# A change to a kernel

A Trainium2 kernel in raw Bass. Each change is traced through the code before it is run; then its result is given, and at the end why.

## The inputs

From the reference program:

~~~python
D_MODEL = 1024
BATCH = 1
SEQ = 512
DEPTH = 1
SSD_HEADS = 8
SSD_HEAD_DIM = 64
SSD_D = SSD_HEADS * SSD_HEAD_DIM
SSD_GROUPS = 2
SSD_STATE = 128
SSD_CONV = 4
SSD_CHUNK = 128
SSD_CONV_DIM = SSD_D + 2 * SSD_GROUPS * SSD_STATE
SSD_COLS = SSD_D + SSD_CONV_DIM + SSD_HEADS
RWKV_HEADS = 8
RWKV_HEAD_DIM = 64
RWKV_D = RWKV_HEADS * RWKV_HEAD_DIM
DECAY_LORA = 64
AAA_LORA = 64
GATE_LORA = 128
RWKV_COLS = 3 * RWKV_D + DECAY_LORA + AAA_LORA + GATE_LORA
RWKV_GN_EPS = 64e-5
D_MIX = SSD_D + RWKV_D
D_IN = SSD_COLS + RWKV_COLS
D_FF = 2816
FFN_CONV = 3
NORM_EPS = 1e-6
D_BRANCH = 512
N_BRANCHES = 3
EPS = 1e-6
GMLP_CHUNK = 128
GMLP_GROUPS = 4
GMLP_GDIM = D_BRANCH // GMLP_GROUPS
GLA_HEADS = 4
GLA_DK = D_BRANCH // 2 // GLA_HEADS
GLA_DV = D_BRANCH // GLA_HEADS
GLA_GATE_RANK = 16
GLA_GATE_TAU = 16.0
GLA_CHUNK = 64
DSA_HEADS = 4
DSA_HDIM = D_BRANCH // DSA_HEADS
DSA_IDX_HEADS = 4
DSA_IDX_DIM = 64
DSA_QBLOCK = 128
DSA_TOPK_MAX = 256
N_BUCKETS = 32
N_GROUPS = 4
def setup_inputs(seed=0):
    out = dict(first_inputs(seed))
    for name, value in second_inputs(seed + 1).items():
        if name != "x":
            out[name + "_2"] = value
    return out
def setup_inputs(seed=0):
    import zlib
    import numpy as np
    out = dict(_drawn_inputs(seed))
    spreads = {}
    factors = {'ssd_conv_b': 2.832,
     'rwkv_w2': 8.0,
     'rwkv_a0': 3.484,
     'rwkv_k_k': 3.451,
     'rwkv_ln_w': 3.072,
     'rwkv_ln_b': 6.892,
     'ffn_conv_b': 3.131,
     'b_mod_2': 4.463,
     'g_norm1_2': 3.131,
     'g_norm2_2': 3.572,
     'gmlp_ln_g_2': 8.0,
     'gmlp_ln_b_2': 27.74,
     'gmlp_b_s_2': 7.537,
     'gla_w_gate2_2': 4.394,
     'gla_b_gate_2': 8.0,
     'gla_norm_g_2': 8.0,
     'dsa_qnorm_g_2': 8.0,
     'dsa_knorm_g_2': 8.0,
     'rel_bias_2': 7.124,
     'b_branch_gate_2': 8.0,
     'b_group_2': 33.08,
     'b_router_2': 37.333}
    for name, (base, spread) in spreads.items():
        noise = np.random.default_rng([zlib.crc32(name.encode()), seed]).standard_normal(out[name].shape)
        drawn = base * np.exp(spread * noise) if base else spread * noise
        out[name] = __import__('jax').numpy.asarray(drawn.astype(out[name].dtype))
    for name, factor in factors.items():
        out[name] = (out[name] * factor).astype(out[name].dtype)
    return out
~~~

## The kernel

This version passes the check below. Parts that the changes do not touch are left out, as marked.

~~~python
from contextlib import ExitStack
import numpy as np
import concourse.bass as bass
from concourse import mybir
F32 = mybir.dt.float32
F32R = mybir.dt.float32r
I32 = mybir.dt.int32
ALU = mybir.AluOpType
ACT = mybir.ActivationFunctionType
AX = mybir.AxisListType
T = 512
P = 128
NT = T // P
D = 1024
KT = D // P
UNIT = 2048
CHUNK = UNIT // 2
RING = 2
PADW = 516
D_FF = 2816
NF = D_FF // 256
# ... lines 22 to 37 left out
AU, AV, GQ, GK, GV, GR, MISC, DQ, DK, DV, IQ, IK = 0, 4, 8, 10, 12, 16, 20, 21, 25, 29, 33, 35
# ... lines 39 to 48 left out
SMALL, N_SMALL = layout(
    [("g_pre_mix", KT), ("g_post_mix", KT), ("g_pre_ffn", KT), ("g_post_ffn", KT),
# ... lines 51 to 54 left out
     ("b_route", 20), ("rel_bias", 4), ("ffn_conv", 16 * NF)])
MATS, N_MATS = layout(
    [("wa2", T), ("g2m", T), ("gate2", 256), ("w_s", 4 * P), ("b_s", T), ("w_route", KT * 20 + P - 16)])
# ... lines 58 to 60 left out
def build(nc, units, fixed, x, skew, out):
    ctx = ExitStack()
    with ctx:
# ... lines 64 to 71 left out
        n_arena = 30176
        arena = ctx.enter_context(nc.sbuf_tensor("arena", [P, n_arena], F32))
        arena_at = nc.sbuf_base - 4 * n_arena
        ps = ctx.enter_context(nc.psum_tensor("psum", [P, 8, T], F32))
        sems = {}
        def sem(name):
            if name not in sems:
                sems[name] = ctx.enter_context(nc.semaphore(name))
            return sems[name]
# ... lines 81 to 83 left out
        def S(name, j=0, n=1, rows=P):
            o, _ = SMALL[name]
            return fix[0:rows, S0 + o + j:S0 + o + j + n]
        def M(name, r0=0, r1=P, a=0, b=None):
            o, w = MATS[name]
            return fix[r0:r1, M0 + o + a:M0 + o + (w if b is None else b)]
        def A(off, n=T, r0=0, r1=P):
            assert off + n <= n_arena, (off, n, n_arena)
            return arena[r0:r1, off:off + n]
# ... lines 93 to 100 left out
        def bank_of(what, k=0):
            return place[what, k][0]
        def filled(eng, what, k=0, it=None):
            b, n, per = place[what, k]
            eng.wait_ge(full[b], n + 1 if it is None else it * per + (n + 1))
        def emptied(eng, what, k=0, it=None):
            b, n, per = place[what, k]
            eng.wait_ge(free[b], n + 1 if it is None else it * per + (n + 1))
        def freed(what, k=0):
            return free[place[what, k][0]]
        class Chain:
            def __init__(self, eng, name):
                self.eng, self.sem, self.n, self.it, self.per = eng, sem(name), 0, None, 0
            def link(self, ins):
                self.n += 1
                ins.then_inc(self.sem, 1)
                self.eng.wait_ge(self.sem, self.n if self.it is None else self.it * self.per + self.n)
            def enter(self, it, per):
                self.it, self.per, self.at = it, per, self.n
            def leave(self, times):
                assert self.n - self.at == self.per, (self.n - self.at, self.per)
                self.n = self.at + self.per * times
                self.it = None
        def part(name, off, cols, base=None):
            return nc.alloc_sbuf_tensor_at(name, [P, cols], F32R, offset=(arena_at if base is None else base) + 4 * off)
        class Weights:
            def __init__(self, name, off):
                self.hi, self.lo = part(name + "_hi", off, 2 * CHUNK), part(name + "_lo", off + 2 * CHUNK, 2 * CHUNK)
# ... lines 129 to 134 stand in the diff
                self.his = hi if hi is not None else part(name + "_hi", hi_off, n * T)
                self.los = part(name + "_lo", lo_off, n * T)
            def raw(self, k):
                return A(self.off + k * T)
            def hi(self, k):
                return self.his[:, k * T:(k + 1) * T]
            def lo(self, k):
                return self.los[:, k * T:(k + 1) * T]
        x_hi = part("normed_hi", 0, KT * T, xn_at)
        PROJ = 0
        YM = N_PROJ * PADW
        WK = YM + 8 * T
        def proj(t, r0=0, r1=P, shift=0):
# ... lines 148 to 153 left out
        w_in1 = Weights("w_in1", WK + 4096)
        CONV = WK + 8192
        class MixIn(Tiles):
            def hi(self, k):
                s = (0, 5, 6, 7, 1, 2, 3, 4)[k]
                return self.his[:, s * T:(s + 1) * T]
        class Triple:
            def __init__(self, name, offs):
                self.parts = [[part(f"{name}{i}_{n}", o, CHUNK) for n, o in zip(("hi", "lo"), pair)]
                              for i, pair in enumerate(offs)]
            def slot(self, q):
                hi, lo = self.parts[q % 3]
                return hi[:, :], lo[:, :]
        y1 = MixIn("y1", KT, YM, None, WK + 6144)
        w_out1 = Triple("w_out1", ((2064, 2064 + CHUNK), (9808, 9808 + CHUNK), (WK + 4608, WK + 10240)))
# ... lines 169 to 188 left out
        k_strict, k_incl, k_level0t = [C(name, b=CH) for name in ("strict64", "incl64", "level0t")]
        k_ident, k_level0, k_level5 = [C(name, a=CH) for name in ("strict64", "incl64", "level0t")]
        k_level = [k_level0] + [A(WK + 11264 + i * CH, CH) for i in range(4)] + [k_level5]
        gt_all = xn.rearrange("p a b -> p (a b)")[:, 0:2048].rearrange("p (t h i) -> p t h i", t=NT, h=8)
        h_all = A(PROJ, 2048).rearrange("p (t h i) -> p t h i", t=NT, h=8)
        def rows_of(i):
            return slice(i * CH, (i + 1) * CH)
        def chunks(ap, i):
            return ap.rearrange("p (t i c) -> p t i c", t=NT, i=2)[:, :, i, :]
        TW = PROJ + DT * PADW
        SG = PROJ + ZZ * PADW
        mod_rows = proj(ZZ + 4)[:, 0:256]
        mod_rows2 = [[A(at_ + 256 * j, 256) for j in range(2)] for at_ in (28800, 17920)]
# ... lines 202 to 208 stand in the diff
                self.hi, self.lo = (lambda i: acts.hi(2 * sub + i)), (lambda i: acts.lo(2 * sub + i))
        acts_of = [Pair(0), Pair(1)]
        def at(j, m, k):
            return m * j + k if isinstance(j, int) else j[0] * (2 * m) + (m * j[1] + k)
        def p2(t, r0=0, r1=P):
            return A(t * T, T, r0, r1)
        W2 = 36 * T
        g_VT, g_WS, g_SQ = W2, IQ * T, W2
        l_AT, l_B, l_KT, l_VT = W2, W2 + 2048, GK * T, GV * T
        l_ST = l_B
        lv_E = [tiny[:, m * T:(m + 1) * T] for m in range(2)]
        lv_QK = [fix[:, M0 + m * T:M0 + (m + 1) * T] for m in range(2)]
        one_hot = A(W2 + 3072, 64)
        sq_gla = [A(l_AT + i * T) for i in range(4)]
        sq_qk = A(IK * T)
        d_MA, d_SC, d_LG = W2 + 256, W2 + 1536, W2 + 1536
        d_RL, d_PT = (MISC * T, W2 + 2688), (W2 + 2560, MISC * T)
        d_HK = (AU * T, AU * T + 896, IQ * T, IQ * T + 896)
        d_VT, d_BR = DV * T, (DV + 2) * T
        SQ2 = AU * T
        MG = GQ * T
# ... lines 230 to 236 stand in the diff
        merged2 = Tiles("merged2", KT, MG, None, W2)
        x_row = A(8192, ROW)
        x_rows = A(12288, NT * ROW).rearrange("p (t c) -> p t c", t=NT)
        route_rows = A(16896)
        g_route = A(17408, KT * 32).rearrange("p (k c) -> p k c", k=KT)
        ring_at = ring_base
        res_at = xn_at - 4 * KT * T
        e_hi = [part(f"expert_hi{i}", 0, 4096, b) for i, b in enumerate((arena_at + 4 * 18432, arena_at, res_at))]
        e_lo = [part(f"expert_lo{i}", 0, 4096, b) for i, b in enumerate((xn_at, arena_at + 4 * 26080, arena_at + 4 * 4096))]
        e_raw = [xn.rearrange("p a b -> p (a b)"), A(26080, 4096), A(4096, 4096)]
        e_down = [A(8192, UNIT), A(8192 + UNIT, UNIT), ring[:, 0, :]]
        sel_at = C0 + CONSTS["sel16"][0]
        xt_at = [(sel_at, fix_at), (12288, None), (14336, None)]
        xt_hi = [part(f"rows_hi{i}", o, D, at_) for i, (o, at_) in enumerate(xt_at)]
        xt_lo = [part(f"rows_lo{i}", o + D, D, at_) for i, (o, at_) in enumerate(xt_at)]
# ... lines 252 to 290 left out
        rt_w = [small(16) for _ in range(5)]
        rt_s = [small(4) for _ in range(8)]
# ... lines 293 to 303 left out
        ov, rank, delta = [late(4) for _ in range(3)]
        slot, gid_m, gid, gid_f = late(4).bitcast(I32), late(9), late(3), late(9)
        gid_i = late(9).bitcast(I32)
        rs4, rt_p, rt_e = late(4), late(64), late(16)
        slots = nc.dram_tensor("slots", (NB * P, ROW), F32, kind="Internal").ap()
# ... lines 309 to 311 left out
        def _(pe):
            chunk = [0]
            def mm(o, l, r, start=True, stop=True):
                return nc.tensor.matmul(o, l, r, start=start, stop=stop)
# ... lines 316 to 318 left out
            def open_(what, k, b, it=None, per=0):
                if used[b]:
                    pe.wait_ge(free[b], used[b] if it is None else it * per + used[b])
                place[what, k] = (b, used[b], per)
                used[b] += 1
                return PSB[b]
            def close(last, what, k=0):
                last.then_inc(full[place[what, k][0]], 1)
            def take(weights, it=None, per=0):
                q = chunk[0]
                chunk[0] += 1
                pe.wait_ge(sem("split_ready"), q + 1 if it is None else it * per + (q + 1))
                return weights.slot(q)
            def norm_sum(what, srcs, ones, ready, b=4):
                o = open_(what, 0, b)
                for k, src in enumerate(srcs):
                    pe.wait_ge(*ready(k))
# ... lines 336 to 338 left out
            def token_sums(what, srcs, ready, b=4):
                o = open_(what, 0, b)
                for k, src in enumerate(srcs):
                    pe.wait_ge(*ready(k))
                    for j in range(4):
                        last = mm(o[32 * j:32 * j + 32, 0:P], C("ones", P, 0, 32), src[:, j * P:(j + 1) * P],
                                  k == 0, k == len(srcs) - 1)
                close(last, what)
# ... lines 347 to 353 left out
            def tile_of(w, nk, width, col, rhs, o, first, ready=None):
                hi, lo = [part_.rearrange("p (k c) -> p k c", k=nk) for part_ in w]
                c = slice(col, col + P)
                for k in range(nk):
                    if ready:
                        pe.wait_ge(sem(ready), k + 1)
                    begun = mm(o, hi[:, k, c], rhs.hi(k), k == 0, False)
                    if first and k == 0:
                        begun.then_inc(sem("split_used"), 1)
                    mm(o, lo[:, k, c], rhs.hi(k), False, False)
                    last = mm(o, hi[:, k, c], rhs.lo(k), False, k == nk - 1)
                return last
            def steps_of(w, rhs, o, ks, ready, used=None):
                hi, lo = [part_.rearrange("p (k c) -> p k c", k=KT) for part_ in w]
                for k in ks:
                    pe.wait_ge(sem(ready), k + 1)
                    begun = mm(o, hi[:, k, :], rhs.hi(k), k == 0, False)
                    if k == used:
                        begun.then_inc(sem("split_used"), 1)
# ... lines 373 to 378 stand in the diff
                    o = open_(what, t0, b0 + t0 % nb)
                    close(tile_of(w, KT, P, 0, rhs, o, True, None if i else ready), what, t0)
                    t0 += 1
            def modulation(i):
                if i:
                    emptied(pe, "mod_rows", i - 1)
                    for j in range(2):
                        c = MOD_COLS + 2 * (i - 1) + j
                        last = mm(PSB[7][:, c:c + 1], mod_rows[:, j * P:(j + 1) * P], sel4[:, :])
                    if i == N_MOD1:
                        last.then_inc(sem("mod_ready"), 1)
                        return
                rows_of_unit(i, W_MOD_UNIT + i, 7)
            def rows_of_unit(i, u, b):
                pe.wait_ge(sem(f"weights{u % RING}_loaded"), 16 * (u // RING + 1))
# ... lines 394 to 425 left out
            project("proj", 14, w_in1, in1, ready="xn_ready", left_out=1)
            chunk[0] += 1
# ... lines 428 to 430 left out
            for i in range(3):
                for t in range(NT):
                    last = tr(o[:, (i * NT + t) * 8:(i * NT + t + 1) * 8], ym([0, 5, 2][i], 0, 8)[:, t * P:(t + 1) * P])
                    if i == 0 and t == 0:
                        last.then_inc(sem("split_used"), 1)
# ... lines 436 to 442 left out
            def prepare(m, step, b):
                c = slice(m * P, (m + 1) * P)
                if step == 1:
                    pe.wait_ge(sem("tanh_ready"), 1)
                    close(mm(open_("a_low", m, b), M("wa2", CH, P)[:, c], proj(WA, CH, P)), "a_low", m)
                if step == 2:
                    close(mm(open_("w_low", m, b), M("wa2", 0, CH)[:, c], A(TW, T, 0, CH)), "w_low", m)
# ... lines 450 to 455 left out
                if step == 4:
                    norm_sum(f"sum_bonus{m}", [pr_INV], C("blk64"), lambda _: (sem("bonus_in"), m + 1), b)
# ... lines 458 to 499 left out
            def ssd_sums(g, b):
                token_sums(f"sum_ssd{g}", [proj(XS + 2 * g + i) for i in range(2)],
# ... lines 502 to 664 left out
            def open_mix(t):
                w_mix[t] = take(w_out1)
                if t == 1:
                    pe.wait_ge(sem("mod_added"), 1)
                o_mix[t] = open_("mix", t, (6, 7, 5, 4, 0, 1, 2, 3)[t])
            def mix(t, ks, used=None):
                last = steps_of(w_mix[t], y1, o_mix[t], ks, "y_ready", used)
                if ks[-1] == KT - 1:
                    close(last, "mix", t)
            def gate(m):
                if m == 0:
                    pe.wait_ge(sem("sg_ready"), 1)
                close(mm(open_("gate", m, 1 + m % 3), M("g2m", a=m * P, b=(m + 1) * P), A(SG)), "gate", m)
            for cn in range(1, NC - 1):
# ... lines 679 to 687 left out
                else:
                    if cn == 5:
                        open_mix(0)
                    mix(0, (0,) if cn == 5 else (1,), 0)
            emptied(pe, ("s", NC - 2))
            def sum_y(m):
                emptied(pe, ("rwkv_y", 0), m)
                norm_sum(f"sum_y{m}", [ew(m)], C("blk64"),
                         lambda _: (freed(("rwkv_y", 1), m), place[("rwkv_y", 1), m][1] + 1), 4 + m % 2)
# ... lines 697 to 715 left out
            mix(0, (2, 3))
            sum_y(3)
            open_mix(1)
            mix(1, (0, 1))
# ... lines 720 to 726 left out
            mix(1, (2, 3))
# ... lines 728 to 732 left out
                    for e in range(2):
                        a = 32 * j + 8 * m + 4 * e
                        last = mm(o[rows_of(e), j * P:(j + 1) * P], C("ident", P, a, a + 1).to_broadcast([P, CH]), v_rs[:, 0:P])
                close(last, "y_rs", m)
            open_mix(2)
            mix(2, (0, 1))
            for k in range(4, KT):
                mix(0, (k,))
                mix(1, (k,), KT - 1)
                if k in (5, 6):
                    mix(2, (k - 3,))
            for t in range(2, KT):
# ... lines 745 to 765 stand in the diff
                for m in range(KT):
                    if m % 4 == 0:
                        w = take(w_ff, it, 12)
                    k = (phase, sub, m)
                    o = open_(kind + "_down", k, 4 + m % 4, it, 4)
                    close(tile_of(w, 2, T, m % 4 * P, acts_of[sub], o, m % 4 == 0), kind + "_down", k)
            def gated(kind, n):
                times = (n - 1) // 2
                with pe.Fori(0, times) as it:
                    up(kind, "loop", 1, it)
                    down(kind, "loop", (it, 0), it)
                    up(kind, "loop", 0, it)
                    down(kind, "loop", (it, 1), it)
                for b in range(8):
                    used[b] += (2 if b < 4 else 4) * (times - 1)
                chunk[0] += 12 * (times - 1)
                if n % 2 == 0:
                    up(kind, "last", 1)
                    down(kind, "last", n - 2)
                down(kind, "last", n - 1)
            up("ffn", "first", 0, ready="ffn_in_ready")
            last_columns(0)
            gated("ffn", NF)
            sq8b = [A(F_CMB + k * T) for k in range(KT)]
            sums("sum_post_ffn", sq8b, "sq_post_ffn")
            spread_rs("sum_post_ffn")
            last_rows(1, 0)
# ... lines 793 to 806 stand in the diff
                last = tr(o[:, g * P:(g + 1) * P], M("w_s")[:, g * P:(g + 1) * P])
            close(last, "w_s")
            project("p2", 3, w_in2, in2, 8)
            norm_sum("gmlp_mean", [p2(AV + k) for k in range(4)], C("ones"), lambda k: (free[bank_of("p2", AV + k)], place["p2", AV + k][1] + 1))
            project("p2", 2, w_in2, in2, 14)
            sums("gmlp_var", [A(g_SQ + k * T) for k in range(4)], "sq_gmlp")
            project("p2", 1, w_in2, in2, 18)
            spread_rs("gmlp_var")
            project("p2", 1, w_in2, in2, 22)
            pe.wait_ge(sem("gmlp_v_ready"), 4)
            for t in range(NT):
                o = open_("gmlp_vt", t, 4 + t)
                for k in range(4):
# ... lines 820 to 824 left out
            for g in range(4):
                o = open_("mixed", g, 4 + g)
                for t in range(NT):
                    c = slice(t * P, (t + 1) * P)
                    mm(o[:, c], A(g_VT, 2048)[:, t * T + g * P:t * T + (g + 1) * P], A(g_WS)[:, g * P:(g + 1) * P], True, False)
                    last = mm(o[:, c], C("ones"), M("b_s")[:, g * P:(g + 1) * P], False, True)
# ... lines 831 to 840 left out
            def next_tile(t):
                w = take(w_in2)
                o = open_("p2", t, 5 + t % 2)
                close(tile_of(w, KT, P, 0, in2, o, True), "p2", t)
# ... lines 845 to 910 left out
            for t in range(NT):
                last = tr(o[:, t * P:(t + 1) * P], p2(MISC)[:, t * P:(t + 1) * P])
# ... lines 913 to 917 left out
            def branch_part(n, i, banks):
# ... lines 919 to 922 left out
                if i % 4 < 2:
                    if i % 4 == 0:
                        part_w[0] = take(w_br[n])
                    o = open_(("branch", n), m, bank)
                    close(tile_of(part_w[0], 4, 256, i % 2 * P, ys[n], o, i % 4 == 0), ("branch", n), m)
                else:
                    o = open_(("gates", n), m, bank)
                    close(tile_of(take(w_br[n]), KT, P, 0, in2, o, True), ("gates", n), m)
# ... lines 931 to 976 left out
            for i, (hh, t) in enumerate(pairs):
# ... lines 978 to 986 left out
            for k in range(KT):
                last = mm(o[:, 0:20], mod[:, 24 + k:25 + k].to_broadcast([P, P]), M("w_route")[:, k * 20:(k + 1) * 20],
# ... lines 989 to 998 left out
            for i in range(KT):
                w = take(w_br[2])
                o = open_("mix2", i, i % 4)
                close(tile_of(w, KT, P, 0, merged2, o, True, None if i else "merged_split"), "mix2", i)
# ... lines 1003 to 1049 left out
            def expert_up(s):
# ... lines 1051 to 1054 left out
                hi, lo = [w[s % 3].rearrange("p (u h k c) -> p u h k c", u=2, h=2, k=KT) for w in (e_hi, e_lo)]
                o = open_("expert_up", s, s % 2)
                for k in range(KT):
                    c = slice(k * P, (k + 1) * P)
                    mm(o, xt_hi[xt_of(b)][:, c], hi[:, :, :, k, :], k == 0, False)
                    mm(o, xt_hi[xt_of(b)][:, c], lo[:, :, :, k, :], False, False)
                    last = mm(o, xt_lo[xt_of(b)][:, c], hi[:, :, :, k, :], False, k == KT - 1)
# ... lines 1062 to 1091 left out
        def _(act):
# ... lines 1093 to 1100 left out
            def squares_of_x(dst, name, term=None):
                for k in range(KT):
                    if term:
                        emptied(act, term, k)
                    else:
                        act.wait_ge(sem("x_updated"), n_x[0] + k + 1)
                    f(dst(k), res[:, k, :], ACT.Square).then_inc(sem(name), 1)
                n_x[0] += 0 if term else KT
            def round_hi(tiles, what, shift=None, between=None):
                for k in range(KT):
                    if between:
                        between(k)
# ... lines 1113 to 1116 left out
                    if shift is None:
                        f(tiles.hi(k), tiles.raw(k), ACT.Copy).then_inc(sem("hi_rounded"), 1)
                    else:
                        f(tiles.hi(k), tiles.raw(k), ACT.Identity, bias=shift(k)).then_inc(sem("hi_rounded"), 1)
# ... lines 1121 to 1244 left out
            for m in range(4):
                act.wait_ge(sem("y_joined"), m + 1)
                f(y1.hi(4 + m), y1.raw(4 + m), ACT.Copy).then_inc(sem("y_rounded"), 1)
            for k in range(KT):
                evac("mix", k, xn[:, k, :])
            rstd()
            last_mod_row(0, 0)
            squares_of_x(lambda k: A(SQ1 + k * T), "sq_pre_ffn")
            rstd()
            round_hi(in_ff, "sum_pre_ffn")
            last_mod_row(0, 1)
            def silu_gates(j, phase, sub, it=None):
                for i in range(4):
                    k = (phase, sub, i)
# ... lines 1259 to 1269 left out
            silu_gates(0, "first", 0)
            with act.Fori(0, (NF - 1) // 2) as it:
                silu_gates((it, 1), "loop", 1, it)
                silu_gates((it, 2), "loop", 0, it)
            act.wait_ge(sem("slots_emptied"), 16 * NB)
            for k in range(KT):
                emptied(act, "ffn_down", ("last", 0, k))
# ... lines 1277 to 1279 left out
            squares_of_x(lambda k: A(F_CMB + k * T), "sq_1")
# ... lines 1281 to 1287 left out
            round_hi(in2, "sum_1", lambda k: mod[:, k:k + 1])
            last_mod_row(1, 1)
            for t in range(MISC, MISC + 2):
# ... lines 1291 to 1373 left out
            for k in range(4):
                act.wait_ge(sem("gla_out_ready"), k + 1)
                f(ys[1].hi(k), ys[1].raw(k), ACT.Copy).then_inc(sem("y1_rounded"), 1)
# ... lines 1377 to 1415 left out
            def expert_hi(s, u):
                if s < NX:
                    c = slice(u * UNIT, (u + 1) * UNIT)
                    act.wait_ge(sem(f"expert{s % 3}_{u}_loaded"), 16 * (s // 3 + 1))
# ... lines 1420 to 1439 left out
        def _(dve):
            ch = Chain(dve, "vector_step")
            link = ch.link
# ... lines 1443 to 1461 left out
            def scaled_parts(tiles, what, rs, gain, ready, shift=None, source=None):
                for k in range(KT + 2):
                    if k < KT:
                        if source:
                            emptied(dve, source, k)
                        stt(tiles.raw(k), res[:, k, :], gain(k), rs, ALU.mult, ALU.mult)\
                            .then_inc(sem("scaled") if k < KT - 1 else freed(("rs", what)), 1)
                    if k >= 2:
                        j = k - 2
                        dve.wait_ge(sem("hi_rounded"), n_hi[0] + j + 1)
                        raw, hi = tiles.raw(j), tiles.hi(j).bitcast(F32)
                        if shift is None:
                            tt(tiles.lo(j), raw, hi, ALU.subtract).then_inc(sem(ready), 1)
                        else:
                            stt(tiles.lo(j), raw, shift(j), hi, ALU.add, ALU.subtract).then_inc(sem(ready), 1)
                n_hi[0] += KT
            def split(tiles, k, ready):
                link(V.tensor_copy(tiles.hi(k), tiles.raw(k)))
                tt(tiles.lo(k), tiles.raw(k), tiles.hi(k).bitcast(F32), ALU.subtract).then_inc(sem(ready), 1)
# ... lines 1481 to 1521 left out
            for i, t in enumerate([WA, GL] + list(range(RR, RR + 12))):
# ... lines 1523 to 1751 left out
            for m in range(5):
# ... lines 1753 to 1757 left out
                if m:
                    dve.wait_ge(sem("y_rounded"), m)
                    tt(y1.lo(3 + m), y1.raw(3 + m), y1.hi(3 + m).bitcast(F32), ALU.subtract).then_inc(sem("y_ready"), 1)
# ... lines 1761 to 1764 left out
            def add_normed(src, gain, what, rs):
                for k in range(KT + 1):
# ... lines 1767 to 1771 left out
                    if k:
                        if k == KT:
                            emptied(dve, ("rs", what))
                        tt(x_(k - 1), x_(k - 1), src(k - 1), ALU.add).then_inc(sem("x_updated"), 1)
# ... lines 1776 to 1780 left out
            for k in range(KT):
                emptied(dve, "mix", k)
# ... lines 1783 to 1789 left out
            rs = rstd("sum_pre_ffn", 1.0 / D, 1e-6)
            scaled_parts(in_ff, "sum_pre_ffn", rs, lambda k: S("g_pre_ffn", k), "ffn_in_ready")
            def conv_gate(j, phase, sub, it=None):
                fc0 = at(j, 16, S0 + SMALL["ffn_conv"][0])
                def tap(i, k):
                    return fix[:, bass.ds(fc0 + (4 * i + k), 1)] if it is not None else \
                        fix[:, fc0 + 4 * i + k:fc0 + 4 * i + k + 1]
                if j != 0:
                    dve.wait_ge(sem("ffn_act_ready"), at(j, 2, 0))
                for i in range(4):
                    emptied(dve, "ffn_up", (phase, sub, i), it)
                    u, c = lambda s_: A(F_UB + i * PADW + 3 - s_), A(F_CB + i * T)
                    link(ts(c, u(0), tap(i, 2), tap(i, 3), ALU.mult, ALU.add))
                    link(stt(c, u(1), tap(i, 1), c, ALU.mult, ALU.add))
                    stt(c, u(2), tap(i, 0), c, ALU.mult, ALU.add).then_inc(sem("ffn_taps_used"), 1)
            def finish_gate(j, sub):
                for i in range(2):
                    dve.wait_ge(sem("ffn_silu_ready"), at(j, 2, i + 1))
                    if i == 0:
# ... lines 1809 to 1816 stand in the diff
                    tt(o, o, PSB[4 + m % 4], ALU.add).then_inc(freed(kind + "_down", k), 1)
            conv_gate(0, "first", 0)
# ... lines 1819 to 1825 stand in the diff
                finish_gate((it, 1), 1)
# ... lines 1827 to 1833 stand in the diff
            acc = lambda k: A(F_ACC + k * T)
            rs = rstd("sum_post_ffn", 1.0 / D, 1e-6)
            add_normed(acc, "g_post_ffn", "sum_post_ffn", rs)
            link(stt(gmod[:, :], mod[:, 8:8 + KT], 1.0, S("g1", 0, KT), ALU.add, ALU.mult))
            rs = rstd("sum_1", 1.0 / D, 1e-6)
            scaled_parts(in2, "sum_1", rs, lambda k: gmod[:, k:k + 1], "h_ready", lambda k: mod[:, k:k + 1])
            link(V.memset(one_hot, 0.0))
            V.memset(one_hot[:, 31:32], 1.0).then_inc(sem("one_hot_ready"), 1)
            bt, et, qk = [A(l_B + m * T) for m in range(2)], lv_E, lv_QK
            for m in range(2):
                filled(dve, "forget", m)
                ts(bt[m], PSB[bank_of("forget", m)], S("b_gate", m), None, ALU.add).then_inc(freed("forget", m), 1)
                emptied(dve, "forget", m)
# ... lines 1847 to 1991 left out
            for r in range(16):
# ... lines 1993 to 2001 left out
                if r in (12, 13):
                    for j in (2 * r - 24, 2 * r - 23):
                        dve.wait_ge(sem("y1_rounded"), j + 1)
                        tt(ys[1].lo(j), ys[1].raw(j), ys[1].hi(j).bitcast(F32), ALU.subtract).then_inc(sem("y1_ready"), 1)
# ... lines 2006 to 2045 left out
            for k in range(KT):
                last = ts(g_route[:, k, 0:20], M("w_route")[:, k * 20:(k + 1) * 20], gm2[:, k:k + 1])
# ... lines 2048 to 2074 left out
            first = ids[:, 7:11].unsqueeze(1).to_broadcast([P, NT, 4])
            def first_of(hot, below):
                link(stt(hot, below, 0.0, first, ALU.is_equal, ALU.mult))
# ... lines 2078 to 2082 left out
            link(stt(oh, ex, 0.0, first, ALU.is_equal, ALU.mult))
# ... lines 2084 to 2126 left out
            link(V.tensor_copy(slot, rank))
# ... lines 2128 to 2188 left out
                if s + 2 < NX:
                    expert_lo(s + 2)
                if i == 0 and b:
                    add_rows(b - 1)
                if i == 0 and b + 1 < NB:
                    scale_of(b + 1)
                if i == 2 and b + 1 < NB:
                    split_rows(b + 1)
            add_rows(NB - 1)
        @block.gpsimd
        def _(pool):
            ch = Chain(pool, "pool_step")
            unit, chunk = [0], [0]
# ... lines 2202 to 2212 stand in the diff
                    if it is not None:
                        pool.sem_inc(sem("chunk_waited"), 1)
# ... lines 2215 to 2233 stand in the diff
            split_units(w_in1, 14, last=1)
            pool.wait_ge(sem("split_ready"), 2 * 14 - 1)
            nc.gpsimd.iota(token, [[P, NT]], base=0, channel_multiplier=1).then_inc(sem("split_ready"), 1)
            unit[0] += N_MOD1
            filled(pool, ("U5", 3), 1)
            for q in range(KT):
                if q % 2 == 0:
                    unit_loaded(unit[0] + q // 2)
                if q == 2:
                    filled(pool, "ry_w", 3)
                if q > 2:
                    pool.wait_ge(sem("split_used"), chunk[0] + q - 1)
                raw = ring[:, (unit[0] + q // 2) % RING, q % 2 * CHUNK:(q % 2 + 1) * CHUNK]
                hi, lo = w_out1.slot(chunk[0] + q)
                ch.link(nc.gpsimd.tensor_scalar(hi, raw, 1.0, 1.0, ALU.mult, ALU.mult))
# ... lines 2249 to 2258 stand in the diff
            split_units(w_br[2], 6 + 4)
            filled(pool, "mix2", KT - 1)
            nc.gpsimd.iota(slot_ids_i, [[1, P]], base=0, channel_multiplier=0).then_inc(sem("slot_ids_made"), 1)
            pool.wait_ge(sem("slots_ready"), 1)
            for j in range(8):
                emptied(pool, "x_rows", j)
            pool.wait_ge(sem("slots_emptied"), 16 * NB)
            for t in range(NT):
                nc.gpsimd.indirect_dma_start(slots[:, :], bass.IndirectOffsetOnAxis(ap=slot[:, t:t + 1], axis=0),
                                             x_rows[:, t, :], None).then_inc(sem("rows_placed"), 16)
            for b in range(NB):
                pool.wait_ge(sem("rows_out"), b + 1)
# ... lines 2271 to 2276 left out
        def _(sp):
            for t in range(NT):
                sp.dma_start(A(XT + t * D, D), x[t * P:(t + 1) * P, :]).then_inc(sem(f"x{t}_loaded"), 16)
            for u in range(RING):
                sp.dma_start(ring[:, u, :], units[u, :, :]).then_inc(sem(f"weights{u}_loaded"), 16)
# ... lines 2282 to 2284 left out
            def place_of(u):
                if u in mods:
                    return W_MOD_UNIT + mods[u]
                if u == W_MOD2_UNITS[1] - 1:
                    return W_IN2_UNIT + MISC // 2
                if W_IN2_UNIT < u <= W_IN2_UNIT + MISC // 2:
# ... lines 2291 to 2294 left out
            def load_unit(u):
# ... lines 2296 to 2299 left out
                    sp.wait_ge(sem("split_ready"), halves_split(before))
                sp.dma_start(ring[:, u % RING, :], units[place_of(u), :, :]).then_inc(sem(f"weights{u % RING}_loaded"), 16)
            def stream(first, end):
                times = (end - first) // RING
                with sp.Fori(0, times) as i:
                    for j in range(RING):
                        u = first + j
                        sp.wait_ge(sem("split_ready"), i * (2 * RING) + halves_split(u - RING))
                        sp.dma_start(ring[:, u % RING, :],
                                     units[bass.ds(RING * i + place_of(u), 1), :, :].rearrange("a p n -> (a p) n"))\
                            .then_inc(sem(f"weights{u % RING}_loaded"), 16)
                for u in range(first + RING * times, end):
# ... lines 2312 to 2318 left out
            stream(W_MOD2_UNITS[1] + 4, W_IN2_UNIT + MISC // 2 + 1)
            stream(W_IN2_UNIT + MISC // 2 + 1, W_EXP_UNIT)
# ... lines 2321 to 2323 left out
            def unit_of(s, kind):
                b, i = s // 4, s % 4
                first, last = b == 0 and i == 0, b == 3 and i == 3
                if b < 4:
                    return W_EXP_UNIT + 12 * b + 3 * i + (first - 1, int(first), 4 - 2 * last)[kind]
                r = regs[b - 4]
                if kind < 2:
                    return (r[1] if i == 0 else r[0]) + (W_EXP_UNIT + 3 * i + kind - 1)
                return (r[2] if i == 3 else r[0]) + (W_EXP_UNIT + 3 * i + 4)
            def load_up(s):
                if s >= 3:
                    filled(sp, "expert_up", s - 3)
                for u in range(2):
                    load(e_raw[s % 3][:, u * UNIT:(u + 1) * UNIT], unit_of(s, u), f"expert{s % 3}_{u}_loaded")
# ... lines 2338 to 2362 left out
            regs = [[sp.value_load(gid_i[0:1, 3 * c + j:3 * c + j + 1], min_val=lo, max_val=hi)
                     for c, (lo, hi) in enumerate(((0, 36), (1, 36), (0, 34)))] for j in range(3)]
# ... lines 2365 to 2377 left out
def _rwkv_tiles(a):
    r, w, k, v, lo, g = np.split(a, np.cumsum([512, 64, 512, 512, 64]), axis=-1)
    return np.concatenate([w, lo, g, r, k, v], axis=-1)
def _constants():
# ... lines 2382 to 2399 left out
    return np.concatenate([np.broadcast_to(out[k], (P, w)).astype(f) for k, (_, w) in CONSTS.items()], 1)
def _prepare(i):
# ... lines 2402 to 2424 left out
    gate_chunks = _units_1024(gates).reshape(-1, P, 2, CHUNK).transpose(0, 2, 1, 3).reshape(24, P, CHUNK)
    for n in range(3):
        b = i["w_branch_2"][0, n].reshape(4, P, 4, 256).transpose(2, 1, 0, 3).reshape(4, P, CHUNK)
        for q in range(4):
            branch += [b[q], gate_chunks[8 * n + 2 * q], gate_chunks[8 * n + 2 * q + 1]]
    branch = np.stack(branch).reshape(-1, 2, P, CHUNK).transpose(0, 2, 1, 3).reshape(-1, P, UNIT)
# ... lines 2431 to 2434 left out
    fc = fc.reshape(4, 2, NF, 2, P).transpose(4, 2, 1, 3, 0).reshape(P, 16 * NF)
# ... lines 2436 to 2449 left out
    for k, (_, n) in SMALL.items():
        assert small[k].shape == (P, n), (k, small[k].shape)
    route = order([i["w_group_2"][0], i["w_router_2"][0]], 1)
    mats = {"wa2": order([i["rwkv_w2"][0], i["rwkv_a2"][0]]), "g2m": i["rwkv_g2"][0],
            "gate2": np.pad(i["gla_w_gate2_2"][0], ((0, P - 16), (0, 0))),
# ... lines 2455 to 2460 left out
def kernel(**inputs):
# ... lines 2462 to 2465 left out
    aps = [nc.dram_tensor(k, v.shape, F32, kind="ExternalInput").ap() for k, v in arrays.items()]
    skew = nc.dram_tensor("bias_rows", (4, 2 * T), F32, kind="Internal").ap()
    out = nc.dram_tensor("out", (T, D), F32, kind="ExternalOutput").ap()
# ... lines 2469 to 2471 left out
~~~

## The check

Each version is built for the chip and then run in the instruction-level simulator with its race detector on. The run must end, and the outputs must be finite and agree with the reference within bounds. A version can fail by a data race, a semaphore race, a deadlock, NaN or inf, wrong values, a read of memory that it has not written, or a refusal by the build. The simulator fills memory that was never written with NaN and refuses most reads of bytes that still belong to an earlier tile.

## Change 1, to the kernel above

~~~diff
--- before.py
+++ after.py
@@ -129,6 +129,16 @@
             def slot(self, q):
                 c = slice(q % 2 * CHUNK, (q % 2 + 1) * CHUNK)
                 return self.hi[:, c], self.lo[:, c]
+        class WeightsAfter(Weights):
+            def __init__(self, name, off, chunk, hi_off, lo_off):
+                super().__init__(name, off)
+                self.chunk = chunk
+                self.first = [part(name + n, o, CHUNK) for n, o in (("_first_hi", hi_off), ("_first_lo", lo_off))]
+            def slot(self, q):
+                if q == self.chunk:
+                    hi, lo = self.first
+                    return hi[:, :], lo[:, :]
+                return super().slot(q)
         class Tiles:
             def __init__(self, name, n, lo_off, hi=None, hi_off=None):
                 self.off = lo_off
@@ -202,7 +212,9 @@
         MOD_COLS = 256
         F_UB, F_CB, F_ACC, F_ACT, F_CMB, F_IN, F_W = 0, 2064, 4112, 8208, 12304, 20496, 24592
         in_ff = Tiles("in_ff", KT, F_IN, x_hi)
-        w_ff = Weights("w_ff", F_W)
+        q_ff = 2 * 14 + KT
+        q_in2 = q_ff + 6 * NF
+        w_ff = WeightsAfter("w_ff", F_W, q_ff, 8208, 13344)
         acts = Tiles("acts", 4, F_ACT, None, F_ACT + 2048)
         class Pair:
             def __init__(self, sub):
@@ -230,7 +242,7 @@
         sig = [[p2(t) for t in (IQ, IQ + 1, IK, MISC)], [tiny[:, 0:T], tiny[:, T:2 * T]],
                [A(W2 + 4096 + i * T) for i in range(4)]]
         in2 = Tiles("in2", KT, n_arena - 4096, x_hi)
-        w_in2 = Weights("w_in2", n_arena - 8192)
+        w_in2 = WeightsAfter("w_in2", n_arena - 8192, q_in2, 16400, 16400 + CHUNK)
         w_br = [Weights("w_br0", W2 + 3552)] * 2 + [Weights("w_br", DK * T)]
         ys = [Tiles("ya", 4, AU * T, None, AV * T), Tiles("yb", 4, GR * T, None, AV * T),
               Tiles("yc", 4, DQ * T, None, AU * T)]
@@ -373,6 +385,19 @@
                     mm(o, lo[:, k, :], rhs.hi(k), False, False)
                     last = mm(o, hi[:, k, :], rhs.lo(k), False, k == KT - 1)
                 return last
+            def pair_of_tiles(weights, rhs, outs, ready):
+                w = [[part_.rearrange("p (k c) -> p k c", k=KT) for part_ in take(weights)] for _ in range(2)]
+                o = [open_(what, k, b) for what, k, b in outs]
+                for k in range(KT):
+                    pe.wait_ge(sem(ready), k + 1)
+                    for i, (hi, lo) in enumerate(w):
+                        begun = mm(o[i], hi[:, k, :], rhs.hi(k), k == 0, False)
+                        if k == i * (KT - 1):
+                            begun.then_inc(sem("split_used"), 1)
+                        mm(o[i], lo[:, k, :], rhs.hi(k), False, False)
+                        last = mm(o[i], hi[:, k, :], rhs.lo(k), False, k == KT - 1)
+                        if k == KT - 1:
+                            close(last, *outs[i][:2])
             def project(what, n_units, weights, rhs, t0=0, b0=0, nb=4, ready=None, left_out=0):
                 for i in range(2 * n_units - left_out):
                     w = take(weights)
@@ -745,21 +770,23 @@
                 if t > 2:
                     open_mix(t)
                 mix(t, range(4 if t == 2 else 0, KT), 4 if t == 2 else 0)
-            def sums(what, names, ready):
-                token_sums(what, names, lambda k: (sem(ready), k + 1))
+            def sums(what, names, ready, b=4):
+                token_sums(what, names, lambda k: (sem(ready), k + 1), b)
             sq8 = [A(SQ1 + k * T) for k in range(KT)]
             sums("sum_post_mix", sq8, "sq_post_mix")
             spread_rs("sum_post_mix")
             last_rows(0, 0)
-            sums("sum_pre_ffn", sq8, "sq_pre_ffn")
+            sums("sum_pre_ffn", sq8, "sq_pre_ffn", 0)
             spread_rs("sum_pre_ffn")
             last_rows(0, 1)
             def up(kind, phase, sub, it=None, ready=None):
-                for i in range(4):
+                if ready:
+                    pair_of_tiles(w_ff, in_ff, [(kind + "_up", (phase, sub, i), i) for i in range(2)], ready)
+                for i in range(2 if ready else 0, 4):
                     w = take(w_ff, it, 12)
                     k = (phase, sub, i)
                     o = open_(kind + "_up", k, i, it, 2)
-                    close(tile_of(w, KT, P, 0, in_ff, o, True, None if i else ready), kind + "_up", k)
+                    close(tile_of(w, KT, P, 0, in_ff, o, True), kind + "_up", k)
             def down(kind, phase, j, it=None):
                 sub = j % 2 if isinstance(j, int) else j[1] % 2
                 pe.wait_ge(sem(kind + "_act_ready"), at(j, 2, 2))
@@ -793,14 +820,17 @@
             for i in range(2):
                 close(mm(open_("bias_row", i, 6 + i)[0:4, :], S("rel_bias", 0, 4), C("bucket", P, i * T, (i + 1) * T)),
                       "bias_row", i)
-            sums("sum_1", sq8b, "sq_1")
+            sums("sum_1", sq8b, "sq_1", 0)
             spread_rs("sum_1")
             last_rows(1, 1)
-            project("p2", 1, w_in2, in2, MISC, ready="h_ready")
-            emptied(pe, "p2", MISC)
-            for m in range(2):
-                close(mm(open_("forget", m, 4 + m), M("gate2")[:, m * P:(m + 1) * P], p2(MISC)), "forget", m)
-            project("p2", 4, w_in2, in2)
+            pair_of_tiles(w_in2, in2, [("p2", MISC + i, i) for i in range(2)], "h_ready")
+            for t in range(8):
+                w = take(w_in2)
+                close(tile_of(w, KT, P, 0, in2, open_("p2", t, t % 4), True), "p2", t)
+                if t == 0:
+                    emptied(pe, "p2", MISC)
+                    for m in range(2):
+                        close(mm(open_("forget", m, 4 + m), M("gate2")[:, m * P:(m + 1) * P], p2(MISC)), "forget", m)
             last_columns(1)
             o = open_("w_s", 0, 6)
             for g in range(4):
@@ -1809,8 +1839,8 @@
                         dve.wait_ge(sem("ffn_taps_used"), at(j, 4, 4))
                     link(tt(acts.raw(2 * sub + i), A(F_CB + i * T), A(F_CB + (2 + i) * T), ALU.mult))
                     split(acts, 2 * sub + i, "ffn_act_ready")
-            def accumulate(kind, phase, sub, it=None):
-                for m in range(KT):
+            def accumulate(kind, phase, sub, it=None, tiles=range(KT)):
+                for m in tiles:
                     k = (phase, sub, m)
                     filled(dve, kind + "_down", k, it)
                     o = A(F_ACC + m * T)
@@ -1819,7 +1849,7 @@
             last_mod(0)
             finish_gate(0, 0)
             times = (NF - 1) // 2
-            with dve.Fori(0, times) as it:
+            with dve.Fori(0, times - 1) as it:
                 ch.enter(it, 24)
                 conv_gate((it, 1), "loop", 1, it)
                 accumulate("ffn", "loop", 0, it)
@@ -1827,7 +1857,15 @@
                 conv_gate((it, 2), "loop", 0, it)
                 accumulate("ffn", "loop", 1, it)
                 finish_gate((it, 2), 0)
-            ch.leave(times)
+            ch.leave(times - 1)
+            it = times - 1
+            conv_gate((it, 1), "loop", 1, it)
+            accumulate("ffn", "loop", 0, it)
+            finish_gate((it, 1), 1)
+            conv_gate((it, 2), "loop", 0, it)
+            accumulate("ffn", "loop", 1, it, range(4))
+            finish_gate((it, 2), 0)
+            accumulate("ffn", "loop", 1, it, range(4, KT))
             accumulate("ffn", "last", 0)
             emptied(dve, "ffn_down", ("last", 0, 6))
             emptied(dve, "ffn_down", ("last", 0, 7))
@@ -2202,11 +2240,11 @@
             def unit_loaded(u, it=None, per=0):
                 v = 16 * (u // RING + 1)
                 pool.wait_ge(sem(f"weights{u % RING}_loaded"), v if it is None else it * (16 * per // RING) + v)
-            def split_unit(weights, i, it=None, halves=2):
+            def split_unit(weights, i, it=None, halves=2, first=0):
                 u, q = unit[0] + i, chunk[0] + 2 * i
                 unit_loaded(u, it, 2)
-                for c in range(halves):
-                    if i:
+                for c in range(first, halves):
+                    if i > 1 or i == 1 and (c or weights not in (w_ff, w_in2)):
                         pool.wait_ge(sem("split_used"), q + c if it is None else it * 4 + (q + c))
                     raw = ring[:, u % RING, c * CHUNK:(c + 1) * CHUNK]
                     hi, lo = weights.slot(q + c)
@@ -2215,19 +2253,29 @@
                     first = nc.gpsimd.tensor_scalar(hi, raw, 1.0, 1.0, ALU.mult, ALU.mult)
                     ch.link(first)
                     nc.gpsimd.tensor_tensor(lo, raw, hi.bitcast(F32), ALU.subtract).then_inc(sem("split_ready"), 1)
-            def split_units(weights, n, between=0, last=2):
+            def split_units(weights, n, last=2):
                 split_unit(weights, 0)
-                unit[0] += between
-                times = (n - 1) // 2
+                split_rest(weights, 1, n, last)
+            def split_rest(weights, begun, n, last=2):
+                times = (n - begun) // 2
                 with pool.Fori(0, times) as it:
                     ch.enter(it, 4)
-                    split_unit(weights, 1, it)
-                    split_unit(weights, 2, it)
+                    split_unit(weights, begun, it)
+                    split_unit(weights, begun + 1, it)
                 ch.leave(times)
-                if n % 2 == 0:
+                if (n - begun) % 2:
                     split_unit(weights, n - 1, None, last)
                 unit[0] += n
                 chunk[0] += 2 * n
+            def split_after(weights, n, what, k, n_updated):
+                split_unit(weights, 0, None, 1)
+                filled(pool, what, k)
+                split_unit(weights, 0, None, 2, 1)
+                unit[0] += 2
+                pool.wait_ge(sem("x_updated"), n_updated)
+                split_unit(weights, 1, None, 1, 0)
+                split_unit(weights, 1, None, 2, 1)
+                split_rest(weights, 2, n)
             nc.gpsimd.iota(ids_i[:, 0:4], [[P, 4]], base=0, channel_multiplier=0).then_inc(sem("ids_ready"), 1)
             nc.gpsimd.iota(ids_i[:, 4:7], [[1, 3]], base=0, channel_multiplier=0).then_inc(sem("ids_ready"), 1)
             nc.gpsimd.iota(ids_i[:, 7:11], [[-1, 4]], base=4, channel_multiplier=0).then_inc(sem("ids_ready"), 1)
@@ -2249,10 +2297,8 @@
                 nc.gpsimd.tensor_tensor(lo, raw, hi.bitcast(F32), ALU.subtract).then_inc(sem("split_ready"), 1)
             unit[0] += 4
             chunk[0] += KT
-            filled(pool, "mix", KT - 1)
-            split_units(w_ff, 3 * NF, 2)
-            filled(pool, "ffn_down", ("last", 0, KT - 1))
-            split_units(w_in2, 18, 2)
+            split_after(w_ff, 3 * NF, "mix", KT - 1, KT)
+            split_after(w_in2, 18, "ffn_down", ("last", 0, KT - 1), 2 * KT)
             filled(pool, "p2", 35)
             split_units(w_br[0], 2 * 6)
             filled(pool, "dsa_y", 3)
~~~

### Trace

1. Diff, in order.
- `WeightsAfter`: one chunk number (`self.chunk`) is placed at separate addresses, all others in the usual two slots.
- `q_ff`, `q_in2`; `w_ff` first chunk at arena columns 8208 and 13344.
- `w_in2` first chunk at 16400 and 16400 + CHUNK = 17424.
- `pair_of_tiles`: two tiles interleaved over k, touching `split_used`, `full`, `h_ready` or `ffn_in_ready`.
- `sums` gains a bank argument; `sum_pre_ffn` and `sum_1` go to bank 0.
- `up` with `ready` pairs tiles 0 and 1, banks 0 and 1.
- `p2` MISC and MISC+1 are paired in banks 0 and 1; `p2` 0..7 follow, with `forget` after tile 0.
- `accumulate` gains `tiles`; the DVE loop runs `times - 1` trips, the last is peeled and reordered.
- Pool: `split_unit` gets `first` and a narrower `split_used` wait; `split_rest` and `split_after` are new.

2. Chunk numbers. Pool counts 2·14 = 28 for `w_in1`, then KT = 8, so `w_ff` starts at 36 = `q_ff`. PE takes 27, adds `chunk[0] += 1`, then takes eight in `open_mix`: also 36. NF = 11, so `w_ff` spans 66 chunks and `w_in2` starts at 102 = `q_in2`. Inside Fori bodies, could the Python-time `q` equal the special number again? PE's first loop `take` is q = 40, Pool's is 40 as well. Both sides address the same parts.

3. `split_used` with the pair. Tile 0 increments at k = 0 and tile 1 at `k == i * (KT - 1)`, so at k = 7. Count 37 means chunk 36 has begun. Count 38 is issued behind all matmuls of chunk 36, and the Trainium skill's TensorE page states that matmuls start and complete in program order. Chunk 39 overwrites slot 1 (chunk 37) and waits for `q + c` = 38 + 1 = 39, that is, chunk 38 begun, hence chunk 37 finished. Chunk 38 goes to regular slot 0, which chunk 36 no longer occupies, so dropping its wait is covered. `split_rest(weights, 2, n)` starts at q = 40 and waits for 40: chunk 39 begun, so chunk 38 is finished. The next trip adds 4. The same arithmetic holds from 102.

4. Units and parity. `split_rest` with begun = 2, n = 33: times = 15, odd remainder, so `split_unit(weights, 32)`. With n = 18: times = 8, no remainder. `unit[0] += 2` occurs before unit 1, after unit 0, as the former `between` did. Chain per trip: two units of two halves, 4 links, matching `ch.enter(it, 4)`.

5. Could Pool's new `x_updated` wait close a cycle? It waits for KT, then 2·KT, which come from `add_normed`. That needs `sum_post_mix` (or `sum_post_ffn`) on PE, issued ahead of `last_rows`. It needs no later Pool chunk: for the second one, all `w_ff` chunks are already split. No cycle appears in the printed lines.

6. DVE peel. times = 5; Fori runs 4 trips, `ch.leave(4)`, then it = 4 with Python integers. `at((4,1),2,0)` = 4·4 + 2 = 18, the value the loop's fifth trip would give. `filled(..., 4)` gives 4·per + n + 1. Chain continues from at + 96. Moving `accumulate` tiles 4..7 behind `finish_gate((it, 2), 0)`: PE issues `up(loop, 0)` before `down(loop, (it, 1))`, and `down` tiles 4..7 need only tiles 0..3 freed, which the earlier `range(4)` does. The gate therefore does not wait for the delayed half.

7. `w_ff` early chunk at 8208..9232 and 13344..14368. It is written while mix tiles may still run, since `filled(pool, what, k)` now stands after half 0. The `w_out1` slot 0 is 2064..4112 and slot 1 is 9808..11856: no overlap. `y1.lo` starts at YM = N_PROJ·516; N_PROJ is left out, as is SQ1, so those two edges are not decided here. `acts.raw(0)` at 8208 is written only by `finish_gate(0, 0)`, after `ffn_up` tiles are filled, so chunk 36 is read by then.

8. `w_in2` early chunk. hi is 16400..17424, lo is 17424..18448. It is written by Pool in `split_unit(weights, 0, None, 1)`, before `filled(pool, what, k)` on the last `ffn_down`. Ffn buffers: F_CMB tiles end at 12304 + 4096 = 16400, and F_IN begins at 20496, so none of the F_ areas reaches it. Who else uses the gap? The line `mod_rows2 = [[A(at_ + 256 * j, 256) for j in range(2)] for at_ in (28800, 17920)]` does: 17920..18176 and 18176..18432. Both lie inside lo's 17424..18448, at its columns 496..752 and 752..1008.

9. Which phase uses 17920? The outer list has two places and the printed calls include `last_mod_row(0, 0)`, `(0, 1)`, and `(1, 1)`, with `last_rows(1, 0)`, `(1, 1)` on PE. The bodies are left out. In the second phase `in2` raw and lo occupy n_arena − 4096 = 26080..30176, which covers 28800..29312. `last_columns(1)` comes after the `p2` tiles, when `in2.lo` is live. So the second phase can only use the 17920 pair, and the first uses 28800, which is clear of `w_ff` (24592..28688).

10. Ordering of the writes. Phase 1 on ACT ends with `round_hi(in2, "sum_1", ...)` then `last_mod_row(1, 1)`. On PE, `pair_of_tiles(w_in2, in2, ...)` reads lo at step k, columns 128k..128k+128, after `h_ready` reaches k + 1. `h_ready` follows `hi_rounded` of the same tile, so it comes from ACT work that precedes `last_mod_row(1, 1)`. Nothing printed makes ACT's write to columns 752..1008 wait for PE's reads at k = 5, 6, 7. Could `last_rows(1, 1)` supply the order? PE issues it before the pair, so its completion says nothing about later reads.

11. Row 0 as well. Its ACT write to columns 496..752 depends on `last_rows(1, 0)`, whose unit, U+1, occupies the other ring slot than U, the early unit. Loading it depends on unit U−1's halves being split. Neither that nor the `ffn_down` matmuls depends on the early chunk 102, so Pool's write and ACT's write have no printed order. On the usual schedule Pool is first and ACT then replaces lo columns before the pair reads them: wrong low parts too.

12. Did the previous version have this conflict? `w_in2` was wholly at 21984..26080, clear of 17920..18432. The overlap is new with 16400 + CHUNK.

13. Remaining places. `sum_1` in bank 0 and the pair in banks 0 and 1 pass through `open_`, which waits for `free`. Regular `w_in2` slots overlap `in_ff.lo` and `w_ff`, but they wait for the last `ffn_down` filled. `forget` waits `emptied(pe, "p2", MISC)` after tile 0 is issued to bank 0, whose own `open_` needs the same release; no cycle.

14. Weighing: the counting closes, but the early low chunk of `w_in2` shares bytes with the second phase's modulation rows. ACT's write against PE's matmul reads, and against Pool's write, is unordered, so the race detector should report first. If every pair happened to be ordered through unseen lines, a refused read of the overwritten bytes could follow instead.

Verdict before the run: it fails with a data race (chance of passing: 8 in 100).

### Result

The version failed with a data race.

~~~text
RaceCondition: Single-core race (core 0)
WRITE(arena) without proper synchronization with prior op WRITE(w_in2_first_lo_72) which is Pool instruction #213, but this WRITE is only synchronized with Pool instructions through #211.
Prior Instruction I-13888 :  PL TensorTensor wait:S[pool_step]>=102 out=[dt.float32r@w_in2_first_lo_72_set:[[1024, 128], [1, 1024]]] in=[dt.float32@weight_ring_set+2048:[[4096, 128], [1, 1024]], dt.float32@w_in2_first_hi_71_set:[[1024, 128], [1, 1024]]] op=AluOpType.subtract  update:S[split_ready]++1
Current Instruction I-9823 : ACT Activation wait:S[bank5_full]>=67 out=[dt.float32@arena_set+17920:[[30176, 128], [1, 256]]] in=[dt.float32@psum_set+2560:[[4096, 128], [1, 256]], 0, 1, 0] func=ActivationFunctionType.Copy  update:S[bank5_free]++1
~~~

## Trying a fix

Steps 8 and 11 already found this. Pool instruction #213 writes `w_in2_first_lo` over 17424..18448; the ACT Copy writes 256 columns at `arena` 17920, synchronized with Pool only through #211. The low part needs bytes clear of `mod_rows2`. Columns 18432..19456 begin where those rows end and stop below `F_IN`.

~~~diff
--- before.py
+++ after.py
@@ -243,5 +243,5 @@
                [A(W2 + 4096 + i * T) for i in range(4)]]
         in2 = Tiles("in2", KT, n_arena - 4096, x_hi)
-        w_in2 = WeightsAfter("w_in2", n_arena - 8192, q_in2, 16400, 16400 + CHUNK)
+        w_in2 = WeightsAfter("w_in2", n_arena - 8192, q_in2, 16400, W2)
         w_br = [Weights("w_br0", W2 + 3552)] * 2 + [Weights("w_br", DK * T)]
         ys = [Tiles("ya", 4, AU * T, None, AV * T), Tiles("yb", 4, GR * T, None, AV * T),
~~~

`W2` is 36 * 512 = 18432, the end of the second modulation row, and the part ends at 19456, below `F_IN` at 20496. The later `l_AT` and `g_VT` data share these columns, but the printed lines put their inputs behind the pair of tiles that reads the chunk. No count changes. The remaining risk is a left-out write, such as that of the bias rows, in 16400..17424 or 18432..19456, or a second fault hidden so far. Chance of passing: 77 in 100.

The patched version failed with a data race.

~~~text
RaceCondition: Single-core race (core 0)
WRITE(arena) without proper synchronization with prior op READ(w_in2_first_hi_71) which is Pool instruction #213, but this WRITE is only synchronized with Pool instructions through #211.
Prior Instruction I-13888 :  PL TensorTensor wait:S[pool_step]>=102 out=[dt.float32r@w_in2_first_lo_72_set:[[1024, 128], [1, 1024]]] in=[dt.float32@weight_ring_set+2048:[[4096, 128], [1, 1024]], dt.float32@w_in2_first_hi_71_set:[[1024, 128], [1, 1024]]] op=AluOpType.subtract  update:S[split_ready]++1
Current Instruction I-9845 : ACT Activation wait:S[bank7_full]>=48 out=[dt.float32@arena_set+16384:[[30176, 4], [1, 512]]] in=[dt.float32@psum_set+3584:[[4096, 4], [1, 512]], 0, 1, 0] func=ActivationFunctionType.Copy  update:S[bank7_free]++1
~~~

### A second try, on top of the first

The first fault is gone: the ACT write at 17920 is no longer named. Another, hidden by it, now shows, and the first patch fell short by leaving the high part at 16400. ACT copies 512 columns on 4 partitions from byte 3584 of bank 7 (`psum_set+3584`), the bank of `bias_row` 1, to `arena` 16384, so it covers 16384..16896. The high part covers 16400..17424. Pool instruction #213 reads that part to form the low one, and ACT is synchronized only through #211. `bias_row` needs nothing of chunk 102, so no count orders the two. Moving the chunk's placement, which the change introduced, is enough. Columns 16896..17920 lie exactly between this write and `mod_rows2`, and hold 1024 columns. Row 0 likely lies below 16384, since no earlier conflict was reported.

~~~diff
--- before.py
+++ after.py
@@ -243,5 +243,5 @@
                [A(W2 + 4096 + i * T) for i in range(4)]]
         in2 = Tiles("in2", KT, n_arena - 4096, x_hi)
-        w_in2 = WeightsAfter("w_in2", n_arena - 8192, q_in2, 16400, W2)
+        w_in2 = WeightsAfter("w_in2", n_arena - 8192, q_in2, IQ * T, W2)
         w_br = [Weights("w_br0", W2 + 3552)] * 2 + [Weights("w_br", DK * T)]
         ys = [Tiles("ya", 4, AU * T, None, AV * T), Tiles("yb", 4, GR * T, None, AV * T),
~~~

`IQ * T` is 33 * 512 = 16896, so the high part ends at 17920 and touches neither the bias copy nor the modulation rows; the low part stays at 18432..19456. `g_WS` starts at 16896 too, but its transposes are issued after the pair has read the chunk. Counts stay as they were. A left-out write into either range, or a later fault in the peeled loop, is what could still fail. Chance of passing: 82 in 100.

The patched version passed the check.

The run confirms the placement at 16896..17920 and 18432..19456 in the simulator; the patched version was not run on a chip. It cures the fault by separating bytes and gives up none of the early split. "byte 3584 of bank 7" is false: 3584 is 7 · 512 fp32 elements, the start of bank 7. The place of bias row 0, and that `l_AT` is written later, were guesses at left-out lines.

## Why change 1 failed

Two writes, or a read and a write, of shared bytes that nothing orders are a race; that rule is the messages' own. It decides both faults. The early low part shared bytes with the second phase's modulation rows. The early high part shared them with the copy of a bias row, which is a second fault of the same placement and showed only once the first was gone.

Before the change both were harmless: `w_in2` lay wholly at 21984 to 26080, and Pool wrote it only after the last `ffn_down` tile was filled.

A chip would be exposed too: the Trainium skill's architecture overview calls unsynchronised concurrent access to the same memory a real hazard. Either the rows or the weights could be overwritten before use (not run).

The trace in hindsight. The forecast was right. Step 8 decided it, and step 11 named the pair of the first message. Step 8 found one other user of the gap, the modulation rows; the first try's run showed another, a bias row's copy that reaches into the high part. Its destination is in left-out lines.

One clause is false: step 7 says that `acts.raw(0)` is written only by `finish_gate(0, 0)`, while `finish_gate((it, 2), 0)` writes it too. Those calls come later on the same engine, so the step's conclusion about chunk 36 stands.

Steps 9 to 11 rested on left-out bodies of `last_mod_row`, `last_rows` and part of `load_unit`; the first message confirms the 17920 place and the missing order. Step 11's "usual schedule" was a guess. Step 10's pair, the second row against PE's reads, is in no message; the patches remove that overlap as well. Step 7 left two edges open and did not place the third `w_out1` slot, whose WK rests on the left-out N_PROJ. The patched version keeps those `w_ff` addresses and passes in the simulator.

To carry over. When a change moves a weight chunk to a new arena offset or writes it earlier, list every fixed-offset view of that range, for the high and the low part alike, including small scratch rows of other engines, and find the wait that orders each against the new write.
